# A change to a kernel

A Trainium2 kernel in raw Bass. Each change is traced through the code before it is run; then its result is given, and at the end why.

## The inputs

From the reference program:

~~~python
D_MODEL = 1024
BATCH = 1
SEQ = 512
DEPTH = 4
N_MIXERS = 3
EPS = 1e-6
N_GLA = (DEPTH + 2) // 3
N_SGU = (DEPTH + 1) // 3
N_FOX = DEPTH // 3
GLA_HEADS = 4
GLA_DK = D_MODEL // (2 * GLA_HEADS)
GLA_DV = D_MODEL // GLA_HEADS
GLA_KD = GLA_HEADS * GLA_DK
GLA_VD = GLA_HEADS * GLA_DV
GLA_RANK = 16
GLA_NORMALIZER = 16.0
GLA_CHUNK = 64
GLA_IN = 2 * GLA_KD + 2 * GLA_VD + GLA_RANK
SGU_WIDTH = D_MODEL
SGU_GROUPS = 4
SGU_GDIM = SGU_WIDTH // SGU_GROUPS
SGU_CHUNK = 128
SGU_IN = 3 * SGU_WIDTH
FOX_HEADS = 16
FOX_DH = 64
FOX_AD = FOX_HEADS * FOX_DH
FOX_BLOCK = 128
FOX_IN = 4 * FOX_AD + FOX_HEADS
FORGET_BIAS_INIT = 2.0
DEPTH_2 = 2
N_MIXERS_2 = 2
NEG_INF = -1e30
MIX_WIDTH = D_MODEL
TOK_WIDTH = 3 * MIX_WIDTH // 4
MEM_WIDTH = MIX_WIDTH // 4
DILATED_GROUPS = ((128, 1), (512, 4), (2048, 16))
ATT_HEAD_DIM = 64
ATT_HEADS = TOK_WIDTH // ATT_HEAD_DIM
HEADS_PER_GROUP = ATT_HEADS // len(DILATED_GROUPS)
BAND_BLOCK = 64
REL_BUCKETS = 32
REL_MAX_DIST = 1024
def setup_inputs(seed=0):
    out = dict(first_inputs(seed))
    for name, value in second_inputs(seed + 1).items():
        if name != "x":
            out[name + "_2"] = value
    return out
def setup_inputs(seed=0):
    import zlib
    import numpy as np
    out = dict(_drawn_inputs(seed))
    spreads = {}
    factors = {'fox_b_f': 75.176, 'dn_out_norm_2': 19.72, 'fox_g_q': 3.718, 'fox_g_k': 3.915}
    for name, (base, spread) in spreads.items():
        noise = np.random.default_rng([zlib.crc32(name.encode()), seed]).standard_normal(out[name].shape)
        drawn = base * np.exp(spread * noise) if base else spread * noise
        out[name] = jnp.asarray(drawn.astype(out[name].dtype))
    for name, factor in factors.items():
        out[name] = (out[name] * factor).astype(out[name].dtype)
    return out
~~~

## The kernel

This version passes the check below. Parts that the changes do not touch are left out, as marked.

~~~python
import itertools
from contextlib import ExitStack
import concourse.bass as bass
from concourse import mybir
F32 = mybir.dt.float32
F32R = mybir.dt.float32r
I8 = mybir.dt.int8
BF16 = mybir.dt.bfloat16
ALU = mybir.AluOpType
ACT = mybir.ActivationFunctionType
AX = mybir.AxisListType.X
P = 128
S = 512
# ... lines 14 to 16 left out
BW = 512
# ... lines 18 to 22 left out
GH, GDK, GDV = 4, 128, 256
# ... lines 24 to 41 left out
def program(nc, io, out):
    ctx = ExitStack()
    with ctx:
# ... lines 45 to 48 left out
        def sig(prefix, names):
            return Group(**{n: sem(f"{prefix}_{n}") for n in names.split()})
        PS = ctx.enter_context(nc.psum_tensor("PS", [P, 8, 512], F32))
# ... lines 52 to 81 left out
        w_used = sem("w_used")
        ps_evac = sem("ps_evac")
# ... lines 84 to 109 left out
        def add_block(w, pieces, halves=False):
# ... lines 111 to 113 left out
            for k0 in range(0, kt, CK):
                chunks.append(([(at, n, wk[:, k0:k0 + CK, c0:c0 + n]) for at, c0, n in pieces], CK))
# ... lines 116 to 137 left out
        def sp_chunk(n):
            if n >= NS:
                nc.sync.wait_ge(w_used, n - NS + 1)
# ... lines 141 to 143 left out
        def landings():
            total = [0] * NS
            for n, (pieces, _) in enumerate(chunks):
# ... lines 147 to 151 left out
        def act_feed(upto):
            for n in range(fed.act, min(upto + 1, len(chunks))):
                m = width(n)
                nc.scalar.wait_ge(w_landed[n % NS], landed_at[n])
                if n >= NS:
                    nc.scalar.wait_ge(w_used, n - NS + 1)
                nc.scalar.activation(w_hi[:, n % NS, :, 0:m], w_raw[:, n % NS, :, 0:m], ACT.Copy).then_inc(w_hidone, 1)
            fed.act = max(fed.act, upto + 1)
        def dve_feed(upto):
            for n in range(fed.dve, min(upto + 1, len(chunks))):
                m = width(n)
                nc.vector.wait_ge(w_hidone, n + 1)
                nc.vector.tensor_tensor(w_lo[:, n % NS, :, 0:m], w_raw[:, n % NS, :, 0:m],
                                        w_hi[:, n % NS, :, 0:m].bitcast(F32), ALU.subtract).then_inc(w_lodone, 1)
            fed.dve = max(fed.dve, upto + 1)
        def ahead(b):
            return b.last + NS - 1
# ... lines 169 to 172 left out
        def form_pass(form, n, c, k, a_hi, a_lo, start, stop):
            if form[0] == "T":
                _, bank, at = form
# ... lines 176 to 178 left out
            _, bank, order, t, at, m = form
# ... lines 180 to 182 left out
        def pe_block(b, forms, a_hi, a_lo, act_ready=None):
            if b.before:
                nc.tensor.wait_ge(ps_evac, b.before.ev)
            for c in range(b.n):
# ... lines 187 to 190 left out
                for form in forms:
                    for k in range(CK):
                        mm = form_pass(form, n, c, k, a_hi, a_lo, c == 0 and k == 0, c == b.n - 1 and k == CK - 1)
                mm.then_inc(w_used, 1)
# ... lines 195 to 207 left out
        small = sig("small", "landed split mm read turned")
# ... lines 209 to 219 left out
        def small_project(n, m, bank=1):
# ... lines 221 to 232 left out
        add_vec("b_a", io["gla_b_a"].rearrange("l (r p) -> (l r) p", p=P), 2 * GH)
# ... lines 234 to 273 left out
        def pool_setup():
# ... lines 275 to 284 left out
            for l, s in enumerate(LEVELS):
# ... lines 286 to 319 left out
        def act_bands():
            nc.scalar.wait_ge(vecT_done, 2)
            nc.scalar.activation(band.rows[:], PS[0:AHG, 4:7, :], ACT.Copy).then_inc(band_rows, 1)
# ... lines 323 to 411 left out
        def dve_paced(s, chunk, lo, hi, per):
            for i in range(lo, hi, per):
                dve_feed(chunk + (i - lo) // per)
# ... lines 415 to 443 left out
        trans = sig("trans", "out sd sdx xn tr ev sp")
# ... lines 445 to 483 left out
        def trans_pe(cur, nxt, L):
# ... lines 485 to 492 left out
            def out_half(t, h):
                for e, (n, c) in enumerate(cur.ob.win[h]):
# ... lines 495 to 499 left out
                    if t == TT - 1:
                        mm.then_inc(w_used, 1)
# ... lines 502 to 508 left out
            if cur:
                early = cur.ob.body[0:4 if cur.mid else 2]
                ready, late = (z.before for z in sorted(cur.ob.half, key=lambda z: z.before.ev))
                for e, (n, h, c) in enumerate(cur.ob.body):
# ... lines 513 to 517 left out
                    if e >= len(early):
                        for t in range(TT):
                            mm = out_pass(n, h, c, t)
                        mm.then_inc(w_used, 1)
# ... lines 522 to 528 left out
                    if e == len(early) - 1:
# ... lines 530 to 534 left out
                        for n, h, c in early:
                            for t in (0, 1):
                                mm = out_pass(n, h, c, t)
                            mm.then_inc(w_used, 1)
# ... lines 539 to 551 left out
            def unit(u, c0, c1, js=range(4)):
                for c in range(c0, c1):
# ... lines 554 to 568 left out
                    if u == (1 if nxt.halves else TT - 1):
                        mm.then_inc(w_used, 1)
# ... lines 571 to 592 left out
        def trans_act(cur, nxt, L):
            a = nc.scalar
            n0 = TT * L
            def squares(t):
                if t < TT - 1:
                    a.wait_ge(trans.out, (TT - 1) * (L - 1) + t + 1)
                else:
                    a.wait_ge(w_used, cur.ob.last + 1)
# ... lines 601 to 625 left out
            if not nxt:
                act_feed(cur.ob.last)
# ... lines 628 to 630 left out
            if not cur:
# ... lines 632 to 635 left out
                act_feed(f)
                spread(0)
                act_feed(f + 1)
                spread(1)
                act_feed(f + 3)
# ... lines 641 to 643 left out
            act_feed(f + 1)
# ... lines 645 to 653 left out
            act_feed(f + 2)
            xsquares(3)
            act_feed(f + 3)
            spread(2)
            spread(3)
        def trans_dve(cur, nxt, L):
# ... lines 660 to 678 left out
            def split(t):
                ts = slice(t * P, (t + 1) * P)
                v.wait_ge(trans.ev, n0 + t + 1)
                th = tmp[:].rearrange("p (k s) -> p k s", s=P)
                then_dve(v.tensor_copy(hT_hi[:, :, ts], th))
                v.tensor_tensor(hT_lo[:, :, ts], th, hT_hi[:, :, ts].bitcast(F32), ALU.subtract).then_inc(trans.sp, 1)
            f = nxt.ins[0].first if nxt else None
            if not nxt:
                dve_feed(cur.ob.last)
                for t in range(TT):
                    post(t)
                return
            if not cur:
                for t in range(TT):
                    normed(t)
                dve_modfin(0, (7,))
                for t in range(TT):
                    dve_feed(f + (0, 1, 3, 3)[t])
                    split(t)
                return
            dve_feed(f + 1)
            post(0)
            normed(0)
            post(1)
            normed(1)
            split(0)
            post(2)
            split(1)
            normed(2)
            post(3)
            dve_feed(f + 2)
            normed(3)
# ... lines 711 to 717 stand in the diff
            norm_front(q, i)
            q.st = stat
            r = region(f"gla{j}", qT=([P, GH, S],), kT=([P, GH, S],), v=([P, TT, D],), szT=([P, KT, S],),
                       b=([P, GH, S],), E=([P, 2, S],),
                       AT=([P, TT, P],), QX=([P, S],), KXT=([P, TT, P],), St=([P, 3, GDV],), o=([P, TT, GDV],),
                       dec=([P, TT],))
            early = region(f"gla{j}e", qT=([P, GH, S],), kT=([P, GH, S],), v=([P, TT, D],), szT=([P, KT, S],),
                           b=([P, 2, S],), lowT=([GRANK, S],), wa2=([GRANK, GH * GDK],), z=([P, GH, S],))
            r.lowT, r.wa2 = early.lowT, early.wa2
            q.xn = region(f"gla{j}x", xn=([P, TT, D],)).xn
            w = io["gla_w_in"][j]
            kinds = (2, 0, 1, 4, 3, 5)
            wb = project(w, [c * BW for c in kinds])
            V0, Q, K, Z0, V1, Z1 = wb
            ob = add_out(io["gla_w_out"][j])
            q.ins, q.ob, q.halves, q.tok = wb, ob, False, tok_forms(wb[0])
            q.modulated, q.scale, q.bias = (modc_done, i + 1), modc[:, i % 2, 0, :], modc[:, i % 2, 1, :]
            q.a_hi, q.a_lo, q.out_ready = hT_hi, hT_lo, lambda c: (q.os, os_at + CK * c + CK)
            q.grow, q.g_ready = G, (G_done, i + 1)
            NE = 8
            g_small = w.rearrange("(k p) n -> p k n", p=P)[:, :, 6 * BW:6 * BW + GRANK]
            heads = [(h, GH * j + h) for h in range(GH)]
            b_ = lambda h: r.b[:, h, :]
            z_ = early.z[:]
            LB = (7, 4, 5, 6)
            units = [(Z0, 0), (Z0, 1), (Z0, 2), (Z0, 3), (V1, 0), (V1, 1), (V1, 2), (V1, 3), (Z1, 0), (Z1, 1), (Z1, 2), (Z1, 3)]
            def unit_bank(u):
                return (7, 2, 7)[u % 3]
            def unit_made(u):
                b, n = units[u]
                return (w_used, b.last + 1) if n == 3 else (q.fm, 9 * j + 3 * (u // 4) + n + 1)
            def unit_taken(u):
                b, n = units[u]
                return (ps_evac, b.ev) if n == 3 else (q.fe, 9 * j + 3 * (u // 4) + n + 1)
            def turned(g):
                return 0 if g % GH == GH - 1 else 3
            def szT_taken(k):
                return unit_taken((0, 1, 2, 3, 8, 9, 10, 11)[k])
            def load():
                small_load(2 * j, g_small, GRANK)
                for n in range(wb[0].first, wb[-1].last + 1):
                    sp_chunk(n)
                    if n == wb[0].first + NS - 1:
                        nc.sync.wait_ge(*q.region_free)
                        nc.sync.dma_start(r.wa2[:], io["gla_w_a2"][j]).then_inc(q.wa2, 16)
                for n in range(ob.first, ob.last + 1):
                    sp_chunk(n)
            def pe():
# ... lines 766 to 774 stand in the diff
                small_project(2 * j, GRANK)
                k_forms = [T_forms(K)[f] for f in (0, 2, 3, 1)]
                pe_.wait_ge(q.lowTd, j + 1)
                part(K, k_forms, 0)
                pe_.wait_ge(ps_evac, Q.ev)
                pe_.wait_ge(q.wa2, 16 * (j + 1))
                for h, g in heads:
                    pe_.matmul(PS[:, LB[h], :], r.wa2[:, h * GDK:(h + 1) * GDK], r.lowT[:], start=True, stop=True).then_inc(q.lg, 1)
                for c in range(1, K.n):
                    part(K, k_forms, c)
                def finish():
                    pe_.wait_ge(q.szd, KT * (j + 1))
                    pe_mod(i + 1, (2, 3, 1))
                q.mid = finish
                def fill(u, s0, s1):
                    b, n = units[u]
                    bank = unit_bank(u)
                    form = ("tok", bank, natural_tile, n, 0, BW) if b is V1 else ("T", bank, n * P)
                    for s in range(s0, s1):
                        c, k = s // CK, s % CK
                        if k == 0 and n == 0:
                            pe_.wait_ge(w_lodone, b.first + c + 1)
                        mm = form_pass(form, b.first + c, c, k, hT_hi, hT_lo, s == 0, s == KT - 1)
                        if n == 3 and k == CK - 1:
                            mm.then_inc(w_used, 1)
                    if n < 3 and s1 == KT:
                        mm.then_inc(q.fm, 1)
                def turn(g):
                    pe_.wait_ge(q.on, g + 1)
                    if g % GH:
                        pe_.wait_ge(q.szd, 2 * g)
                    for t in range(TT):
                        for f in range(2):
                            mm = pe_.transpose(PS[:, turned(g) + f, t * P:(t + 1) * P], r.o[:, t, f * P:(f + 1) * P], ident[:])
                    mm.then_inc(q.ot, 1)
                for h, g in heads:
                    pe_.wait_ge(q.kq, NE * g + 1)
                    if g:
                        pe_.wait_ge(q.kxs, g)
                    if h:
                        pe_.wait_ge(*unit_taken(3 * h - 2))
                    for t in range(TT):
                        mm = pe_.transpose(PS[:, 2, t * P:(t + 1) * P], r.E[:, 0, t * P:(t + 1) * P], ident[:])
                    mm.then_inc(q.pe_e, 1)
                    for l in range(NE):
                        c = NE * g + l
                        if c >= 2:
                            pe_.wait_ge(q.cp, c - 1)
                        if l:
                            pe_.wait_ge(q.kq, c + 1)
                        for t in range(TT):
                            ts = slice(t * P, (t + 1) * P)
                            a, m = (r.kT[:, h, ts], r.qT[:, h, ts]) if l == 0 else (r.E[:, c % 2, ts], r.E[:, c % 2, ts])
                            mm = pe_.matmul(PS[:, l % 2, ts], a, m, start=True, stop=True)
                        mm.then_inc(q.pe_e if l else q.dg, 1)
                        if l == 0:
                            if h:
                                pe_.wait_ge(*unit_taken(3 * h - 1))
                            else:
                                pe_.wait_ge(q.b_done, GH * (j + 1))
                        if l == 3:
                            pe_.wait_ge(q.kxs, g + 1)
                        if l == 6:
                            pe_.wait_ge(*unit_taken(3 * h))
                        if h < GH - 1:
                            fill(3 * h + (0, 0, 0, 1, 1, 1, 2, 2)[l], *((0, 3), (3, 6), (6, 8), (0, 3), (3, 6), (6, 8), (0, 4), (4, 8))[l])
                        else:
                            fill(3 * h + l // 4, 2 * (l % 4), 2 * (l % 4) + 2)
                        if l == 5 and h:
                            turn(g - 1)
                    if g:
                        pe_.wait_ge(q.szd, 2 * g)
                    if h == 2:
                        pe_.wait_ge(*unit_taken(7))
                    for t in range(3):
                        mm = pe_.matmul(PS[:, 3 + t // 2, (t % 2) * GDV:(t % 2 + 1) * GDV], r.KXT[:, t, :],
                                        r.v[:, t, h * GDV:(h + 1) * GDV], start=True, stop=True)
                    mm.then_inc(q.kv, 1)
                    if g:
                        pe_.wait_ge(q.on, g)
                    pe_.wait_ge(q.cp, NE * (g + 1))
                    pe_.wait_ge(q.qx, g + 1)
                    for t in range(TT):
                        o = PS[:, 5 + t // 2, (t % 2) * GDV:(t % 2 + 1) * GDV]
                        mm = pe_.matmul(o, r.AT[:, t, :], r.v[:, t, h * GDV:(h + 1) * GDV], start=True, stop=t == 0)
                        if t:
                            pe_.wait_ge(q.s, 3 * g + t)
                            mm = pe_.matmul(o, r.QX[:, t * P:(t + 1) * P], r.St[:, t - 1, :], start=False, stop=True)
                    mm.then_inc(q.o, 1)
                fill(11, 0, KT)
                turn(heads[-1][1])
                pe_.wait_ge(*unit_taken(11))
            def act():
                a = nc.scalar
                act_feed(ahead(V0))
                a.wait_ge(w_used, V0.last + 1)
                a.activation(r.v[:, :, 0:BW], PS[:, 0:4, :], ACT.Copy).then_inc(ps_evac, 1)
                act_feed(ahead(Q))
                a.wait_ge(w_used, Q.last + 1)
                a.activation(r.qT[:], PS[:, 4:8, :], ACT.Copy, scale=float(GDK) ** -0.5).then_inc(ps_evac, 1)
                act_feed(ahead(Q) + 1)
                if i == 0:
                    a.wait_ge(band_flat, 16)
                for h, g in heads:
                    a.wait_ge(q.lg, g + 1)
                    ins = a.activation(z_[:, h, :], PS[:, LB[h], :], ACT.Abs, bias=vcol("b_a", GH * j + h, 1))
# ... lines 881 to 890 stand in the diff
                    src = PS[:, unit_bank(u), :]
                    if b is V1:
                        ins = a.activation(r.v[:, n, BW:2 * BW], src, ACT.Copy)
                    else:
                        ins = a.activation(r.szT[:, n + (4 if b is Z1 else 0), :], src, ACT.Silu)
                    ins.then_inc(ps_evac if n == 3 else q.fe, 1)
                def squares(g):
                    a.wait_ge(q.o, g + 1)
                    for t in range(TT):
                        then_act(a.activation(ajunk[:, 0:GDV], PS[:, 5 + t // 2, (t % 2) * GDV:(t % 2 + 1) * GDV], ACT.Square,
                                              scale=float(GDV) ** -0.5, accum_out=stat[:, 40 + t:41 + t]))
                    a.activation(stat[:, 44:48], stat[:, 40:44], ACT.Sqrt, bias=eps[:]).then_inc(q.rstd, 1)
# ... lines 903 to 910 stand in the diff
                            take(3 * h)
                        if l == 7:
                            take(3 * h + 1)
                        for n in feed_at(h, l):
                            act_feed(n)
                        if l == 1:
                            a.wait_ge(q.pe_e, NE * g + 1)
                            if g:
                                a.wait_ge(q.kv, g)
                            a.activation(r.KXT[:].rearrange("p t s -> p (t s)"), PS[:, 2, :], ACT.Copy).then_inc(q.kxs, 1)
                        if l == 2:
                            if g:
                                a.wait_ge(q.o, g)
                            if h == 0:
                                a.wait_ge(q.b_done, GH * (j + 1))
                            a.activation(r.dec[:], b_(h).rearrange("p (t s) -> p t s", t=TT)[:, :, P - 1], ACT.Exp,
                                         scale=1 / 16).then_inc(q.dec, 1)
                            a.activation(r.QX[:], b_(h), ACT.Exp, scale=1 / 16).then_inc(q.dec, 1)
                        if l == 3 and h:
                            squares(g - 1)
                squares(heads[-1][1])
                act_feed(ob.first + 3)
                take(11)
                act_feed(ob.first + 5)
            def feed_at(h, l):
                return [Z0.first + n for n, at in enumerate([None] * 6 + [(1, 2), (1, 3), (1, 4), (1, 5), (2, 5), (2, 6), (2, 7), (3, 0)])
                        if at == (h, l)]
            def pool():
                p = nc.gpsimd
                pool_mod(i + 1, 28)
                for h, g in heads:
                    p.wait_ge(q.b_done, g + 1)
                    bt = b_(h).rearrange("p (t s) -> p t s", t=TT)
                    for l in range(NE):
                        c = NE * g + l
                        if c >= 2:
                            p.wait_ge(q.pe_e, c - 1)
                        if h == 0 and l == 1:
                            p.wait_ge(q.e, NE * g + 1)
                            p.wait_ge(q.b_done, g + 3)
                            p.memset(r.AT[:], 0.0).then_inc(q.at0, 1)
                            p.wait_ge(q.at0, j + 1)
                        e = r.E[:, c % 2, :]
                        if l == 0:
                            p.tensor_tensor(e.rearrange("p (t s) -> p t s", t=TT),
                                            bt[:, :, P - 1:P].to_broadcast([P, TT, P]), bt, ALU.subtract).then_inc(q.e, 1)
                            continue
                        s = LEVELS[l - 1]
                        ev = e.rearrange("p (n z s) -> p n z s", z=2, s=s)
                        bv = b_(h).rearrange("p (n z s) -> p n z s", z=2, s=s)
                        ref = bv[:, :, 0, s - 1:s].to_broadcast([P, S // (2 * s), s])
                        p.tensor_tensor(ev[:, :, 1, :], bv[:, :, 1, :], ref, ALU.subtract)
                        p.tensor_tensor(ev[:, :, 0, :], ref, bv[:, :, 0, :], ALU.subtract).then_inc(q.e, 1)
                        if l in (3, 4, 5, 7):
                            s = 28 + 6 * h + (3, 4, 5, 7).index(l)
                            mod_loads(p, i + 1, s, s + 1)
                        elif h and l < 3:
                            mod_loads(p, i + 1, 25 + 6 * h + l, 26 + 6 * h + l)
            def dve():
                v = nc.vector
                small_dve(2 * j, GRANK)
                dve_paced(i + 1, V0.last + 1, 0, 20, 3)
                dve_feed(ahead(Q))
                dve_mod(i + 1, 20, 24)
                v.wait_ge(small.mm, 2 * j + 1)
                v.tensor_copy(r.lowT[:], PS[0:GRANK, 1, :]).then_inc(q.lowTd, 1)
                dve_feed(ahead(Q) + 1)
                v.wait_ge(q.lab, j + 1)
                for h, g in heads:
                    then_dve(v.tensor_scalar(b_(h), PS[:, LB[h], :], vcol("b_a", GH * j + h, 1), 0.0, ALU.add, ALU.min))
                    then_dve(v.tensor_tensor(b_(h), b_(h), z_[:, h, :], ALU.subtract))
                    for t in range(TT):
# ... lines 983 to 992 stand in the diff
                        v.wait_ge(q.ot, g)
                    then_dve(v.reciprocal(stat[:, 52:56], stat[:, 44:48]))
                    for t in range(TT):
                        ins = v.tensor_scalar(r.o[:, t, :], PS[:, 5 + t // 2, (t % 2) * GDV:(t % 2 + 1) * GDV],
                                              stat[:, 52 + t:53 + t], None, ALU.mult)
                    ins.then_inc(q.on, 1)
                def gate(h, g):
                    v.wait_ge(q.ot, g + 1)
                    for f in range(2):
                        k = 2 * h + f
                        v.wait_ge(*szT_taken(k))
                        v.scalar_tensor_tensor(out=r.szT[:, k, :], in0=PS[:, turned(g) + f, :], scalar=vcol("g_head", KT * j + k, 1),
                                               in1=r.szT[:, k, :], op0=ALU.mult, op1=ALU.mult).then_inc(q.szd, 1)
                def operand(h):
                    v.wait_ge(w_used, Z1.last + 1)
                    v.wait_ge(q.szd, KT * j + 2 * h + 2)
                    for k in (2 * h, 2 * h + 1):
                        then_dve(v.tensor_copy(hT_hi[:, k, :], r.szT[:, k, :]))
                        v.tensor_tensor(hT_lo[:, k, :], r.szT[:, k, :], hT_hi[:, k, :].bitcast(F32), ALU.subtract).then_inc(q.os, 1)
                for h, g in heads:
                    def copy_level(l):
                        c = NE * g + l
                        v.wait_ge(*((q.pe_e, c + 1) if l else (q.dg, g + 1)))
                        mask = ident[:].bitcast(mybir.dt.int32) if l == 0 else lvl[:, l - 1, :]
                        if l == 0 and g:
                            v.wait_ge(q.o, g)
                        if c:
                            v.wait_ge(q.cp, c)
                        v.copy_predicated(r.AT[:], mask.unsqueeze(1).to_broadcast([P, TT, P]),
                                          PS[:, l % 2, :].rearrange("p (t s) -> p t s", t=TT)).then_inc(q.cp, 1)
# ... lines 1023 to 1039 stand in the diff
                        for n in feed_at(h, l):
                            dve_feed(n)
                        if l in (1, 2, 3, 5, 7):
                            s = 24 + 6 * h + (1, 2, 3, 5, 7).index(l)
                            dve_mod(i + 1, s, s + 1)
                        if l == 4 and h:
                            normalise(g - 1)
                        if l == 6 and h:
                            gate(h - 1, g - 1)
                    copy_level(NE - 1)
                    v.wait_ge(q.kv, g + 1)
                    for t in range(3):
                        kv = PS[:, 3 + t // 2, (t % 2) * GDV:(t % 2 + 1) * GDV]
                        if t == 0:
                            ins = v.tensor_copy(r.St[:, 0, :], kv)
                        else:
                            ins = v.scalar_tensor_tensor(out=r.St[:, t, :], in0=r.St[:, t - 1, :], scalar=r.dec[:, t:t + 1],
                                                         in1=kv, op0=ALU.mult, op1=ALU.add)
                        ins.then_inc(q.s, 1)
                        v.wait_ge(q.s, 3 * g + t + 1)
                    dve_mod(i + 1, 29 + 6 * h, 30 + 6 * h)
                normalise(heads[-1][1])
                dve_feed(ob.first + 1)
                operand(0)
                dve_feed(ob.first + 2)
                operand(1)
                gate(*heads[-1])
                dve_feed(ob.first + 3)
                operand(2)
                operand(3)
                dve_feed(ob.first + 5)
                dve_modfin(i + 1, (2, 3, 1))
            return Group(q=q, load=load, pe=pe, act=act, pool=pool, dve=dve)
        def sgu_layer(i, j):
            q = sig(f"sgu{j}", "bs_in ws_in ws_masked wsT wsTd st_done us mix lsd vn cst gated")
# ... lines 1075 to 1102 left out
            def pe():
# ... lines 1104 to 1109 left out
                def part(b, c0, c1):
                    for c in range(c0, c1):
                        t_.wait_ge(w_lodone, b.first + c + 1)
                        for form in T_forms(b):
                            for k in range(CK):
                                mm = form_pass(form, b.first + c, c, k, hT_hi, hT_lo, c == 0 and k == 0, c == b.n - 1 and k == CK - 1)
                        mm.then_inc(w_used, 1)
# ... lines 1117 to 1143 left out
            def act():
                a = nc.scalar
                for n, b in enumerate(wb):
                    act_feed(ahead(b))
                    a.wait_ge(w_used, b.last + 1)
# ... lines 1149 to 1167 left out
            def dve():
# ... lines 1169 to 1177 left out
                dve_paced(i + 1, ahead(V0) + 1, 10, 19, 3)
                dve_feed(ahead(V1))
# ... lines 1180 to 1188 left out
                dve_feed(ahead(U0) - 3)
# ... lines 1190 to 1196 left out
                dve_paced(i + 1, ahead(U0) - 2, 19, 25, 2)
# ... lines 1198 to 1205 left out
                dve_paced(i + 1, ahead(Z0) - 3, 27, 33, 2)
# ... lines 1207 to 1210 left out
                dve_feed(ahead(Z0))
# ... lines 1212 to 1214 left out
                dve_paced(i + 1, ahead(U1) - 3, 33, 41, 2)
# ... lines 1216 to 1218 left out
                dve_paced(i + 1, ahead(Z1) - 3, 41, 47, 2)
                dve_mod(i + 1, 47, 48)
                dve_feed(ahead(Z1))
                v.wait_ge(w_used, Z1.last + 1)
# ... lines 1223 to 1235 left out
        lens = sig("lens", "sq sum root rows nrm")
        su = sig("su", "sc ttr ex scl pt pts pv po")
        fox_s = sig("fox", "cols lz f1 F_done flat FR0 FR1 FR2 FR3 cm cmb bones")
# ... lines 1239 to 1272 left out
        def fox_layer(i, j):
            q = Group(fox_s)
            q.sc, q.ttr, q.ex, q.scl, q.pt, q.pts, q.pv = su.sc, su.ttr, su.ex, su.scl, su.pt, su.pts, su.pv
# ... lines 1276 to 1280 left out
            r = region(f"fox{j}", qT=([P, KT, S],), kT=([P, KT, S],), v=([P, TT, D],), szT=([P, KT, S],),
# ... lines 1282 to 1291 left out
            tile = lambda n: (r.qT, r.kT)[n % 2][:, n // 2, :]
# ... lines 1293 to 1328 left out
            def pe():
# ... lines 1330 to 1333 left out
                def chunk(c, after=lambda j: None):
                    t_.wait_ge(w_lodone, z.first + c + 1)
                    for j, form in enumerate(T_forms(z)):
                        for k in range(CK):
                            mm = form_pass(form, z.first + c, c, k, hT_hi, hT_lo, c == 0 and k == 0, c == z.n - 1 and k == CK - 1)
                        if j == 3:
                            mm.then_inc(w_used, 1)
# ... lines 1341 to 1373 left out
                def scores(u):
                    for u2 in (u, u + 1):
# ... lines 1376 to 1382 left out
                        t_.matmul(PS[:, u2 % 3, 0:n], r.qT[rows, h // 2, t * P:n], r.kT[rows, h // 2, 0:n], start=True, stop=False)
# ... lines 1384 to 1417 left out
            def act():
# ... lines 1419 to 1424 left out
                for n, b in zip(kinds, wb):
                    if n == 7:
# ... lines 1427 to 1431 left out
                        then_act(a.activation(z, z, ACT.Exp, scale=-1.0))
# ... lines 1433 to 1435 left out
                    act_feed(ahead(b))
                    a.wait_ge(w_used, b.last + 1)
                    src = PS[:, bank_set(b):bank_set(b) + 4, :]
                    if n < 4:
                        a.activation((r.qT, r.kT)[n // 2][:, 4 * (n % 2):4 * (n % 2) + 4, :], src, ACT.Copy).then_inc(ps_evac, 1)
                    elif n < 6:
                        a.activation(r.v[:, :, (n - 4) * BW:(n - 3) * BW], src, ACT.Copy).then_inc(ps_evac, 1)
# ... lines 1443 to 1448 left out
                def evac(u):
# ... lines 1450 to 1453 left out
                    a.activation(PT[:, u % 2, 0:(t + 1) * P], PS[:, 3 + u % 2, 0:(t + 1) * P], ACT.Copy).then_inc(q.pts, 1)
                for u, (h, t) in enumerate(units):
                    a.wait_ge(q.ttr, u + 1)
                    p = pb(u)[:, 0:(t + 1) * P]
                    a.activation(p, p, ACT.Exp, scale=-1.0, bias=r.st[:, u % 3, 0:1], accum_out=r.st[:, u % 3, 1:2]).then_inc(q.ex, 1)
# ... lines 1459 to 1473 left out
            def dve():
                v = nc.vector
                small_dve(1, FH)
                for m, b in enumerate(wb[:-1]):
                    dve_feed(ahead(b))
# ... lines 1479 to 1503 left out
                dve_feed(ahead(wb[-1]))
                def scale(u):
                    h, t = units[u]
                    v.wait_ge(q.ex, u + 1)
# ... lines 1508 to 1517 left out
                for u, (h, t) in enumerate(units):
# ... lines 1519 to 1530 left out
                dve_feed(ob.first + NS - 1)
# ... lines 1532 to 1534 left out
        mem_x = sig("mem", "landed sd xnd tr hf split")
# ... lines 1536 to 1548 left out
        def softmax_units(units, u0, s0, p0, buf):
            Pb, PT, st = buf.P, buf.PT, buf.st
            for u, w in enumerate(units):
                w.u, w.norm_n = u0 + u, s0 + sum(z.norm for z in units[:u + 1])
                w.pair = p0 + w.local_pair
            def pe(gate, late=None, between=None):
# ... lines 1555 to 1559 left out
                def turn(w):
                    t_.wait_ge(*((su.scl, w.norm_n) if w.norm else (su.ex, w.u + 1)))
# ... lines 1562 to 1591 left out
            def act(out_view, between=None):
                a = nc.scalar
                def evac(w):
# ... lines 1595 to 1597 left out
                    a.activation(PT[:, w.u % 2, 0:w.n], PS[:, 3 + w.u % 2, 0:w.n], ACT.Copy).then_inc(su.pts, 1)
                def take(w):
                    a.wait_ge(su.pv, w.u + 1)
                    dst, src = out_view(w, PS[:, 5 + w.pair % 2, :])
                    a.activation(dst, src, ACT.Copy).then_inc(su.po, 1)
                for u, w in enumerate(units):
                    a.wait_ge(su.ttr, w.u + 1)
                    p = Pb[:, w.u % 3, 0:w.n]
                    a.activation(p, p, ACT.Exp, scale=-1.0, bias=w.nm, accum_out=w.den).then_inc(su.ex, 1)
# ... lines 1607 to 1616 left out
            def dve(between=None):
                v = nc.vector
                def scale(w):
                    if not w.norm:
                        return
                    v.wait_ge(su.ex, w.u + 1)
# ... lines 1623 to 1625 left out
                for u, w in enumerate(units):
# ... lines 1627 to 1650 left out
        att_s = sig("att", "bandm bands toe rt wrow e1 e2 wg wb ready am ae")
        def att_layer(l):
# ... lines 1653 to 1674 left out
            kv = add_block(io["mem_w_kv_2"][0], [(0, 0, BW)])
            qm = add_block(w, [(0, 3 * BW + 768, 256)])
            wb = [qk0, qk1, qk2, v0, v12, kv, qm]
# ... lines 1678 to 1718 left out
            FEED_AT = {1: kv.first + 1, 16: kv.first + 2, 17: kv.first + 3, 18: qm.first, 19: qm.first + 1, 27: qm.first + 2,
                       28: qm.first + 3, 31: ob.first, 33: ob.first + 1, 44: ob.first + 2, 46: ob.first + 3, 49: ob.first + 4,
                       51: ob.first + 5}
            fill_block = (v12, v12, v12, v12, kv, kv, qm, qm)
            fill_last = (3, 5, 7)
            fill_bank = (7, 6, 7, 7, 7, 7, 7, 7)
            def fill_made(n):
                return (w_used, fill_block[n].last + 1) if n in fill_last else (q.am, n + 1 - sum(m < n for m in fill_last))
# ... lines 1727 to 1735 left out
            def pe():
                t_ = nc.tensor
                def part(b, forms, c0, c1):
                    if c0 == 0 and b.before:
                        t_.wait_ge(ps_evac, b.before.ev)
                    for c in range(c0, c1):
                        t_.wait_ge(w_lodone, b.first + c + 1)
                        for form in forms:
                            for k in range(CK):
                                mm = form_pass(form, b.first + c, c, k, hT_hi, hT_lo, c == 0 and k == 0, c == b.n - 1 and k == CK - 1)
                        mm.then_inc(w_used, 1)
# ... lines 1747 to 1752 left out
                def fill(n, s0, s1):
# ... lines 1754 to 1758 left out
                    for s in range(s0, s1):
# ... lines 1760 to 1763 left out
                        if b is kv:
# ... lines 1765 to 1775 left out
                        else:
                            form = ("tok", bank, BY4, n, 0, BW) if b is v12 else ("T", bank, (n - 6) * P)
                            mm = form_pass(form, m, c, k, hT_hi, hT_lo, s == 0, s == KT - 1)
                        if n in fill_last and k == CK - 1:
                            mm.then_inc(w_used, 1)
# ... lines 1781 to 1814 left out
            def act():
# ... lines 1816 to 1823 left out
                def block_done(b):
                    act_feed(ahead(b))
                    a.wait_ge(w_used, b.last + 1)
                block_done(qk0)
                dst, src = evac_pair(qk0, 0, 4, r.qk[:, 0:4, :])
                a.activation(dst, src, ACT.Copy, scale=0.125).then_inc(ps_evac, 1)
                pre_act_rows(mq, lambda t: (mem_x.landed, 16), mem_raw, 2)
                act_feed(ahead(qk1) - 2)
# ... lines 1832 to 1834 left out
                a.activation(r.qk[:, 4:6, :], PS[:, s:s + 2, :], ACT.Copy, scale=0.125)
                a.activation(r.qk[:, 6:8, :], PS[:, s + 2:s + 4, :], ACT.Copy).then_inc(ps_evac, 1)
                block_done(qk2)
                s = bank_set(qk2)
                a.activation(r.qk[:, 8:12, :], PS[:, s:s + 4, :], ACT.Copy).then_inc(ps_evac, 1)
                block_done(v0)
                s = bank_set(v0)
                a.activation(r.v[:, :, 0:256], PS[:, s:s + 4, 0:256], ACT.Copy).then_inc(ps_evac, 1)
                def fill_take(n):
                    a.wait_ge(*fill_made(n))
                    src = PS[:, fill_bank[n], :]
                    if n < 4:
                        ins = a.activation(r.v[:, n, 256:768], src, ACT.Copy)
                    elif n < 6:
                        ins = a.activation((r.mk, r.mv)[n - 4][:].rearrange("p a m -> p (a m)"), src, ACT.Copy)
                    else:
                        ins = a.activation(r.qm[:, n - 6, :], src, ACT.Copy, scale=0.125)
# ... lines 1852 to 1854 left out
                def between(u):
                    if u in TAKE_AT:
                        fill_take(TAKE_AT[u])
                    if u in FEED_AT:
                        act_feed(FEED_AT[u])
                    if u == NU + 3:
                        a.wait_ge(q.e1, 1)
                        a.activation(r.Ex, r.Ex, ACT.Exp, scale=-1.0).then_inc(q.e2, 1)
# ... lines 1863 to 1870 left out
            def dve():
                v = nc.vector
                dve_feed(ahead(qk0))
                v.tensor_reduce(out=r.own[:], in_=ident[:].rearrange("p (j t) -> p t j", t=TT), op=ALU.add, axis=AX)
                pre_dve_rows(mq, mem_raw, 2)
                dve_feed(ahead(qk1) - 2)
                pre_dve_cols(mq, r.mhi, r.mlo, 2)
                for b in wb[1:4]:
                    dve_feed(ahead(b))
# ... lines 1880 to 1913 left out
                def between(u):
                    if u - 1 in FEED_AT:
                        dve_feed(FEED_AT[u - 1])
                    if u == NU + 3:
                        lowest()
                    if u == NU + 4:
                        weights()
                        v.wait_ge(w_used, qm.last + 1)
# ... lines 1922 to 1931 left out
        ffn_s = sig("ffn", "sg hid")
        def ffn_layer(l, m):
# ... lines 1934 to 1952 left out
            def act():
                a = nc.scalar
                for n, b in enumerate(wb):
                    act_feed(ahead(b))
                    a.wait_ge(w_used, b.last + 1)
# ... lines 1958 to 1963 left out
            def dve():
                v = nc.vector
                for n, b in enumerate(wb):
                    dve_feed(ahead(b))
# ... lines 1968 to 1987 left out
        def dn_layer(l):
            q = sig("dn", "conv gdve gact gcol mask prep eg D Dx nt at "
# ... lines 1990 to 1993 left out
            q.xm, q.pc, q.xe, q.te, q.tm, q.ym = su.sc, su.ttr, su.ex, su.pts, su.pt, su.pv
# ... lines 1995 to 2034 left out
            kv = add_block(io["mem_w_kv_2"][1], [(0, 0, BW)])
# ... lines 2036 to 2164 left out
            def pe():
                t_ = nc.tensor
                def part(b, forms, c0, c1, a_hi=hT_hi, a_lo=hT_lo):
                    if c0 == 0 and b.before:
                        t_.wait_ge(ps_evac, b.before.ev)
                    for c in range(c0, c1):
                        t_.wait_ge(w_lodone, b.first + c + 1)
                        for form in forms:
                            for k in range(CK):
                                mm = form_pass(form, b.first + c, c, k, a_hi, a_lo, c == 0 and k == 0, c == b.n - 1 and k == CK - 1)
                        mm.then_inc(w_used, 1)
# ... lines 2176 to 2195 left out
                s = bank_set(kv)
                t_.wait_ge(mem_x.split, 2 * KT)
                kv_forms = [("T", s, 0), ("T", s + 1, P), ("tok", s + 2, NAT, 0, 256, 256), ("tok", s + 3, NAT, 1, 256, 256)]
                part(kv, kv_forms, 0, 2, m_.hi, m_.lo)
# ... lines 2200 to 2204 left out
                part(kv, kv_forms, 2, 4, m_.hi, m_.lo)
                t_.wait_ge(ps_evac, kv.ev)
# ... lines 2207 to 2246 left out
            def act():
                a = nc.scalar
                for n, b in zip(kinds, wb):
                    if n == 6:
                        a.wait_ge(lens.sum, 2 * L0 + 2 * NH)
                        a.activation(sq[0], PS[:, 3, :], ACT.Copy).then_inc(lens.rows, 1)
                    act_feed(ahead(b))
                    a.wait_ge(w_used, b.last + 1)
# ... lines 2255 to 2263 left out
                    elif n == 5:
# ... lines 2265 to 2267 left out
                        act_feed(ahead(wb[1]) - 2)
                        pre_act_cols(mq, vcol("mem_norm", KT), 2, halves_of)
                    else:
                        a.activation(m_.qm[:], PS[:, s:s + 2, :], ACT.Copy, scale=0.125).then_inc(ps_evac, 1)
# ... lines 2272 to 2280 left out
                then_act(a.activation(r.g[:], r.g[:], ACT.Exp, scale=-1.0))
                a.activation(r.par[:, 0, :], r.par[:, 0, :], ACT.Exp)
                a.activation(r.g[:], r.g[:], ACT.Ln, bias=1.0).then_inc(q.gact, 1)
                act_feed(ahead(kv))
                a.wait_ge(w_used, kv.last + 1)
                s = bank_set(kv)
                a.activation(m_.mk[:], PS[:, s:s + 2, 0:ML], ACT.Copy)
                a.activation(m_.mv[:], PS[:, s + 2:s + 4, 0:ML], ACT.Copy).then_inc(ps_evac, 1)
# ... lines 2289 to 2291 left out
                a.activation(r.eL[:], r.L[:], ACT.Exp)
                a.activation(r.nE[:], r.G[:], ACT.Exp)
                a.activation(r.kd[:], r.kd[:], ACT.Exp).then_inc(q.gact, 1)
                a.wait_ge(q.gturn, 2)
                a.activation(rows48, PS[0:48, 7, P:2 * P], ACT.Copy).then_inc(q.grows, 1)
                mem.act(lambda w, src: (r.oT[:, w.local_pair, :], src))
                a.wait_ge(su.po, 10)
                def decay_act(n, d):
# ... lines 2300 to 2303 left out
                    a.activation(d_.eb[:] if d else ajunk[:], gr(n, d), ACT.Exp).then_inc(q.eg, 1)
                    a.activation(decay(n, d), decay(n, d), ACT.Exp).then_inc(q.Dx, 1)
# ... lines 2306 to 2310 left out
                def upright_act(n):
                    a.wait_ge(q.tm, B.tm + n + 1)
                    a.wait_ge(q.at, 2 * n + 1)
                    a.activation(Ms[n % 2], PS[:, 7, :], ACT.Copy).then_inc(q.te, 1)
# ... lines 2315 to 2333 left out
                for h in range(NH + 1):
                    n = h + 1
                    for lv in range(1, NL):
                        if h < NH:
                            for g in range(2):
                                if lv < NL - 1:
                                    a.wait_ge(q.pc, joined(h, lv - 1, g))
                                    a.activation(Lm[:, g, :], mixed(d_.TT[:, h % 2], lv, 2 * g, 2), ACT.Copy)
                                a.wait_ge(q.xm, B.xm + nth(h, lv, g))
                                a.activation(X[:, g, :], PS[:, g, 0:2 * P], ACT.Copy).then_inc(q.xe, 1)
# ... lines 2344 to 2364 left out
            def pool():
# ... lines 2366 to 2375 left out
                for lv, s in enumerate(LEVELS):
# ... lines 2377 to 2405 left out
            def dve():
# ... lines 2407 to 2409 left out
                for n, b in zip(kinds, wb):
# ... lines 2411 to 2413 left out
                    dve_feed(ahead(b))
                    if n == 5:
                        pre_dve_rows(mq, mem_raw, 2)
                        dve_feed(ahead(wb[1]) - 2)
                        pre_dve_cols(mq, m_.hi, m_.lo, 2)
                    if n >= 5:
                        continue
                    v.wait_ge(w_used, b.last + 1)
# ... lines 2422 to 2450 left out
                dve_feed(ahead(kv))
# ... lines 2452 to 2606 left out
        for n, layer in enumerate(LAYER):
# ... lines 2608 to 2650 left out
def onehot_tables():
    import numpy as np
    out = np.zeros((len(DILS), NBUCKET + 1, 512), np.float32)
    for g, dil in enumerate(DILS):
        for c in range(512):
            r = c - 255
            step = max(dil // 4, 1)
            if r % step or abs(r // step) > HALF:
                out[g, NBUCKET, c] = NEG
                continue
# ... lines 2661 to 2670 left out
def kernel(**inputs):
# ... lines 2672 to 2676 left out
    for name in NAMES:
        a = np.ascontiguousarray(inputs[name])
        arrays[f"in_{name}"] = a
        io[name] = nc.dram_tensor(f"in_{name}", a.shape, mybir.dt.from_np(a.dtype), kind="ExternalInput").ap()
    arrays["rel_onehot"] = onehot_tables()
    io["rel_onehot"] = nc.dram_tensor("rel_onehot", (3, NBUCKET + 1, 512), F32, kind="ExternalInput").ap()
# ... lines 2683 to 2685 left out
~~~

## The check

Each version is built for the chip and then run in the instruction-level simulator with its race detector on. The run must end, and the outputs must be finite and agree with the reference within bounds. A version can fail by a data race, a semaphore race, a deadlock, NaN or inf, wrong values, a read of memory that it has not written, or a refusal by the build. The simulator fills memory that was never written with NaN and refuses most reads of bytes that still belong to an earlier tile.

## Change 1, to the kernel above

~~~diff
--- before.py
+++ after.py
@@ -711,7 +711,7 @@
             dve_feed(f + 3)
             split(2)
             split(3)
-        gla_s = sig("gla", "lowTd wa2 lg lab b_done e ex kq pe_e dg cp kxs kv s o rstd on ot at0 dec qx fm fe szd")
+        gla_s = sig("gla", "k0 lowTd wa2 lg lab b_done e ex kq pe_e dg cp kxs kv s o rstd on ot at0 dec qx fm fe szd")
         def gla_layer(i, j):
             q = Group(gla_s)
             q.os, os_at = operand_split, KT * i
@@ -766,9 +766,11 @@
                 pe_ = nc.tensor
                 def part(b, forms, c):
                     pe_.wait_ge(w_lodone, b.first + c + 1)
-                    for form in forms:
+                    for n, form in enumerate(forms):
                         for k in range(CK):
                             mm = form_pass(form, b.first + c, c, k, hT_hi, hT_lo, c == 0 and k == 0, c == b.n - 1 and k == CK - 1)
+                        if n == 0 and c == b.n - 1:
+                            mm.then_inc(q.k0, 1)
                     mm.then_inc(w_used, 1)
                 pe_block(Q, T_forms(Q), hT_hi, hT_lo)
                 pe_.wait_ge(ps_evac, V0.ev)
@@ -881,10 +883,13 @@
                 then_act(ins)
                 then_act(a.activation(z_, z_, ACT.Exp, scale=-1.0))
                 a.activation(z_, z_, ACT.Ln, bias=1.0).then_inc(q.lab, 1)
+                a.wait_ge(q.k0, j + 1)
+                a.activation(r.kT[:, 0, :], PS[:, 0, :], ACT.Copy)
+                a.wait_ge(q.e, NE * GH * j + 1)
+                a.activation(r.E[:, 0, :], r.E[:, 0, :], ACT.Exp, scale=1 / 16).then_inc(q.ex, 1)
                 act_feed(ahead(K))
                 a.wait_ge(w_used, K.last + 1)
-                a.activation(r.kT[:], PS[:, 0:4, :], ACT.Copy).then_inc(ps_evac, 1)
-                act_feed(ahead(K) + 1)
+                a.activation(r.kT[:, 1:GH, :], PS[:, 1:4, :], ACT.Copy).then_inc(ps_evac, 1)
                 def take(u):
                     b, n = units[u]
                     a.wait_ge(*unit_made(u))
@@ -903,8 +908,11 @@
                 for h, g in heads:
                     for l in range(NE):
                         c = NE * g + l
-                        a.wait_ge(q.e, c + 1)
-                        a.activation(r.E[:, c % 2, :], r.E[:, c % 2, :], ACT.Exp, scale=1 / 16).then_inc(q.ex, 1)
+                        if h or l:
+                            a.wait_ge(q.e, c + 1)
+                            a.activation(r.E[:, c % 2, :], r.E[:, c % 2, :], ACT.Exp, scale=1 / 16).then_inc(q.ex, 1)
+                        if h == 0 and l == 1:
+                            act_feed(ahead(K) + 1)
                         if l == 0 and h:
                             take(3 * h - 1)
                         if l == 5:
@@ -983,10 +991,9 @@
                         ts = slice(t * P, (t + 1) * P)
                         ins = v.tensor_tensor_scan(b_(h)[:, ts], ones[:], b_(h)[:, ts], 0.0, ALU.mult, ALU.add)
                     ins.then_inc(q.b_done, 1)
-                dve_feed(ahead(K))
-                dve_feed(ahead(K) + 1)
-                v.wait_ge(q.at0, j + 1)
-                v.wait_ge(ps_evac, K.ev)
+                    if h == 2:
+                        v.wait_ge(q.ex, NE * GH * j + 1)
+                        v.tensor_tensor(r.E[:, 0, :], r.E[:, 0, :], r.kT[:, 0, :], ALU.mult).then_inc(q.kq, 1)
                 def normalise(g):
                     v.wait_ge(q.rstd, g + 1)
                     if g % GH:
@@ -1023,17 +1030,25 @@
                     for l in range(NE):
                         c = NE * g + l
                         e = r.E[:, c % 2, :]
+                        if l == 0:
+                            if h:
+                                v.wait_ge(q.ex, c + 1)
+                                v.tensor_tensor(e, e, r.kT[:, h, :], ALU.mult).then_inc(q.kq, 1)
+                            continue
                         v.wait_ge(q.ex, c + 1)
-                        if l == 0:
-                            v.tensor_tensor(e, e, r.kT[:, h, :], ALU.mult).then_inc(q.kq, 1)
-                            continue
                         s = LEVELS[l - 1]
                         ev = e.rearrange("p (n z s) -> p n z s", z=2, s=s)
                         for z, a in ((0, r.kT), (1, r.qT)):
                             ins = v.tensor_tensor(ev[:, :, z, :], ev[:, :, z, :],
                                                   a[:, h, :].rearrange("p (n z s) -> p n z s", z=2, s=s)[:, :, z, :], ALU.mult)
                         ins.then_inc(q.kq, 1)
+                        if h == 0 and l == 1:
+                            dve_feed(ahead(K))
+                            v.wait_ge(q.at0, j + 1)
+                            v.wait_ge(ps_evac, K.ev)
                         copy_level(l - 1)
+                        if h == 0 and l == 1:
+                            dve_feed(ahead(K) + 1)
                         if l == 3:
                             v.wait_ge(q.dec, 2 * g + 2)
                             v.tensor_tensor(r.QX[:], r.QX[:], r.qT[:, h, :], ALU.mult).then_inc(q.qx, 1)
~~~

### Trace

1. The diff, hunk by hunk.
 - `gla_s` gains a semaphore `k0`.
 - PE `part`: on the last chunk the first form's last matmul adds 1 to `q.k0`. `w_used` stays on the last form.
 - ACT: after `lab`, wait `k0`, copy bank 0 to `r.kT[:, 0, :]`, wait `q.e` for c=0, Exp on `E[:, 0]` (`ex`), then `act_feed(ahead(K))`, then copy banks 1..3 to `r.kT[:, 1:GH]` with `ps_evac`.
 - ACT head loop: c=0 of head 0 is skipped; `act_feed(ahead(K) + 1)` moves to l=1.
 - DVE: after `b_done` of h=2, wait `ex`, multiply `E[:, 0]` by `kT[:, 0]`, add to `kq`. The feeds and the waits on `at0` and `ps_evac, K.ev` are removed there.
 - DVE level loop: l=0 works only for h>0; the feeds and both waits go to h=0, l=1, after that level's `kq`.

2. `k0` and bank 0. `k_forms = [T_forms(K)[f] for f in (0, 2, 3, 1)]`, and the old evacuation `PS[:, 0:4, :]` puts K in banks 0..3. The four h slices match `kT[:, h, :]`, so the first form is bank 0. It finishes with `stop` on the last chunk, while forms 2, 3 and 1 go on in other banks. Could ACT collide with PE while reading bank 0? PE writes only banks 2, 3, 1 until the end of K, and the Trainium skill's PSUM page says that different banks run clean. `k0` gains 1 per layer, and the wait is `j + 1`. Only K passes through this `part`, since Q uses `pe_block`; T_forms has four entries by the order list, so `k0` and `w_used` sit on different matmuls. This closes.

3. Feed arithmetic. `feed_at` starts with six `None`, so Z0.first+6 is the first chunk left to it. Hence `ahead(K) + 1` = K.last+NS = Z0.first+5, which gives NS = 6. With CK=2 and KT=8, K has 4 chunks. Before `lab` both engines have fed up to `ahead(Q) + 1` = Q.last+6 = Z0.first+1, which includes all of K. PE can therefore finish K and raise `k0` while ACT and DVE feed nothing.

4. Can ACT block for ever at `a.wait_ge(q.e, NE * GH * j + 1)`? Pool writes c=0 after `p.wait_ge(q.b_done, g + 1)`, and DVE raises that after `lab`, which ACT has already raised. `pool_mod(i + 1, 28)` stands in front of it. Its body is left out, but the old code made DVE wait `at0`, also behind `pool_mod`, with the same dve_mod calls made, so no later DVE mod is needed. No cycle appears in the printed lines.

5. DVE stop at h=2: `v.wait_ge(q.ex, NE * GH * j + 1)`. It needs `e` 1 and `k0` 1, both reachable. Pool at l=1 wants `b_done` g+3, which DVE's h=2 raised just before. PE after its l=0 matmuls wants `b_done` GH*(j+1), raised by h=3, which follows. No cycle.

6. Aliasing of `E` with `early.z`. Walking the two regions in elements: after qT, kT, v, szT, the early region has b (2·S), lowT (S), wa2 (512), which fill r.b's 4·S; z then covers E (2·S), AT (512) and QX (512), if the regions share a base. So z head 0 is `E[:, 0]`. Pool writes it after `b_done` 1, and DVE read z head 0 before that increment. The Exp and the multiply touch only `E[:, 0]`, while z heads 1..3 lie in E[:, 1], AT and QX. Pool's AT memset waits for head 2's `b_done`. This closes.

7. DVE reads `r.kT[:, 0, :]`, whose ACT copy carries no increment. The `ex` increment is on the next ACT activation; ScalarE is strict FIFO by the skill's PSUM page, and its increments fire at completion. DVE waits `ex` first, so the bytes are written before the read.

8. The removed waits. DVE used to do, in order, `v.wait_ge(ps_evac, K.ev)` and then the first `kq` increment. Which accesses relied on that? PE, head 0 (j=0, g=0):
 `pe_.wait_ge(q.kq, NE * g + 1)`; `if g:` skipped; `if h:` skipped; then `pe_.transpose(PS[:, 2, t * P:(t + 1) * P], r.E[:, 0, ...], ident[:])` for t=0..3.
 These write bank 2, which holds K head 2. Old chain: ACT copy of banks 0..3, `ps_evac`, DVE wait, `kq` 1, PE transpose. New chain: ACT Exp, `ex` 1, DVE multiply, `kq` 1, PE transpose. The read of bank 2 is now
 `a.activation(r.kT[:, 1:GH, :], PS[:, 1:4, :], ACT.Copy).then_inc(ps_evac, 1)`,
 which ACT issues after `ex` 1.

9. Does another wait order the ACT read of bank 2 before the transpose? PE's waits between the end of K and the transpose are only `kq` 1. The lines from the K loop to the heads loop define `finish`, `fill` and `turn` without running them. From the `lab` wait on, DVE's waits up to that `kq` are `lab` and `ex` 1, besides its own chain waits in the `then_dve` operations, whose helper is left out; all ACT increments it takes precede the evacuation. Pool's `e` 1 depends on `b_done`. The moved `v.wait_ge(ps_evac, K.ev)` sits after the l=1 `kq`, too late. For j=1, `kxs` g=4 is met by the previous GLA layer's fourth head and adds nothing about K.

10. The timing: after `ex` 1, ACT runs three weight chunks (Z0.first+2 to +4), each with landing and `w_used` waits, then the copy. Meanwhile DVE finishes h=2 and multiplies, and PE starts. ACT may win or lose, but no semaphore decides. If PE wins, kT head 2 gets transposed E data; if both overlap, it is a collision in one bank.

11. The other banks. l=0 matmuls write bank 0, whose read precedes `ex` 1: ordered. Bank 1 is written at l=1 after `kq` 2, which needs `ex` 2, issued after the ACT evacuation: ordered. The fill in bank 7 follows `b_done` GH*(j+1), after DVE read logits there. `copy_level(0)` keeps its `dg` and `at0` waits. DVE head 1's read of `kT[:, 1]` comes after `ps_evac`.

12. Feeds in the loop: PE's fill at l=0 covers s=0..2, chunks Z0.first and +1, already split. At l=1 it wants Z0.first+2, supplied by `dve_feed(ahead(K))` after `kq` 2, which ACT converted earlier. No deadlock.

13. Ranking: the sole fault found is the unordered pair on PSUM bank 2, ACT reading K head 2 against PE transposing head 0's E. The missing order exists on every schedule, so the race detector is expected to report it in the first GLA layer, before any output comparison. The left-out total of semaphores cannot be formed and is not counted against the build.

Verdict before the run: it fails with a data race (chance of passing: 4 in 100).

### Result

The version failed with a data race.

~~~text
PsumBankConflict: PSUM bank conflict (core 0): Activation READ(PS) and the earlier PE WRITE(PS) both use PSUM bank 2, partitions 0-31, and nothing orders them: the earlier instruction is PE instruction #397 and engine Activation is only synchronized with PE instructions through #393.
Prior Instruction I-5687 :  PE Matmult out=[dt.float32@PS_set+1408:[[4096, 128], [1, 128]]] in=[dt.float32@ident_set:[[128, 128], [1, 128]], dt.float32@gla0_E_set+384:[[1024, 128], [1, 128]]] start_tensor_calc=True stop_tensor_calc=True is_transpose=True tile_size=(128, 128) tile_position=(0, 0)  update:S[gla_pe_e]++1
Current Instruction I-1823 : ACT Activation wait:S[w_used]>=12 out=[dt.float32@gla0_kT_set+512:[[2048, 128], [1, 1536]]] in=[dt.float32@PS_set+512:[[4096, 128], [1, 1536]], 0, 1, 0] func=ActivationFunctionType.Copy  update:S[ps_evac]++1
~~~

## Trying a fix

Steps 8 and 9 found it: `PS_set+1408` is bank 2, column 384, the t=3 transpose of `gla0_E`; `PS[:, 1:4, :]`, issued after `w_used` 12, reads that bank. PE needs `ps_evac` at `K.ev` before its first transpose; waiting there leaves the early Exp and multiply in place.

~~~diff
--- before.py
+++ after.py
@@ -816,4 +816,6 @@
                     if h:
                         pe_.wait_ge(*unit_taken(3 * h - 2))
+                    else:
+                        pe_.wait_ge(ps_evac, K.ev)
                     for t in range(TT):
                         mm = pe_.transpose(PS[:, 2, t * P:(t + 1) * P], r.E[:, 0, t * P:(t + 1) * P], ident[:])
~~~

PE now writes bank 2 only after ACT has read banks 1 to 3. ACT's path to that increment needs the feeds through `ahead(K)`, whose slots were freed by K chunks PE has finished, so no cycle appears. The next `ps_evac` increment is ACT's own later one. Both GLA layers take the wait. The remaining risk is a second fault in left-out helpers or the later layer, which the first race hid; this looks small. Chance of passing: 88 in 100.

The patched version passed the check.

The run confirms that the added wait orders the pair, and that no deadlock or later fault shows; the patched version was not run on a chip. It cures the fault. `K.ev` covers the whole evacuation, so PE's `l=0` matmuls into bank 0 and the first fill also wait behind it. That overlap is given up, while the early Exp and multiply stay. No other printed place needs mending.

## Why change 1 failed

The deciding rule is in the message and in the Trainium skill's PSUM page: a TensorE write and a ScalarE access to one bank and quadrant must be ordered. Before the change, DVE waited on `ps_evac` before the first `kq` increment, and PE inherited that order. A chip would be harmed where the two overlap: status 1004 and wrong reads. If PE finishes first, kT head 2 takes transposed E.

The trace in hindsight. The forecast of a data race was right. Step 8 decided it and step 9 excluded another edge. Recounted: NS = 6, three chunks between `ex` 1 and the copy, and K.last = 11, which agrees with the wait on `w_used`. The first result settles that no left-out line orders the pair, including the `then_dve` helper that step 9 named. Step 4 rested on the left-out body of `pool_mod`, and step 6 on the regions sharing a base; the message speaks of neither, and the patched version passed with both as they were. Step 10 left the timing open, and the report needs no particular timing.

To carry over. When a first product is moved ahead of a wait for a whole PSUM evacuation, follow its increment to each consumer and check every bank that consumer reads or writes against the banks still to be evacuated, not just the bank the product came from.
